# A change to a kernel

A Trainium2 kernel in raw Bass. Each change is traced through the code before it is run; then its result is given, and at the end why.

## The inputs

From the reference program:

~~~python
D_MODEL = 1024
BATCH = 1
SEQ = 256
DEPTH = 2
CHUNK = 64
Q_BLOCK = 128
RMS_EPS = 1e-6
D_FF = 2816
POOL_WINDOWS = (2, 4, 8, 16)
POOL_GROUP = D_MODEL // 8
POOL_WIDTH = POOL_GROUP * len(POOL_WINDOWS)
FOX_HEADS = 8
FOX_HEAD_DIM = D_MODEL // (2 * FOX_HEADS)
FOX_WIDTH = FOX_HEADS * FOX_HEAD_DIM
AB_IN = POOL_WIDTH + 3 * FOX_WIDTH + FOX_HEADS
AB_MIX = POOL_WIDTH + FOX_WIDTH
MLA_HEADS = 16
MLA_NOPE = 64
MLA_ROPE = 32
MLA_V = 64
MLA_Q_LORA = 256
MLA_KV_LORA = 128
MLA_IN = MLA_Q_LORA + MLA_KV_LORA + MLA_ROPE
ROPE_THETA = 10000.0
N_EVEN = (DEPTH + 1) // 2
N_ODD = DEPTH // 2
N_A_LAYERS = DEPTH // 2
N_B_LAYERS = DEPTH - N_A_LAYERS
EPS = 1e-6
NEG = -1e30
M_HEADS = 8
M_DV = D_MODEL // M_HEADS
M_DQK = M_DV // 2
M_CHUNK = 64
N_QH = 16
N_KVH = 4
HEAD_DIM = 64
CMP_BLOCK = 32
CMP_STRIDE = 16
CMP_HIDDEN = 256
SEL_BLOCK = 64
SEL_TOPK = 16
WINDOW = 512
Q_BLOCK_2 = 64
FORCE_SCORE = 1e4
_drawn_inputs = setup_inputs
def setup_inputs(seed=0):
    out = dict(first_inputs(seed))
    for name, value in second_inputs(seed + 1).items():
        if name != "x":
            out[name + "_2"] = value
    return out
def setup_inputs(seed=0):
    import zlib
    import numpy as np
    out = dict(_drawn_inputs(seed))
    spreads = {}
    factors = {'mla_q_norm': 6.131,
     'mla_kv_norm': 4.02,
     'ffn_norm_2': 3.245,
     'a_g_head_2': 5.45,
     'kv_norm_2': 8.0,
     'cmp_pe_2': 8.0,
     'k_norm_2': 8.0,
     'b_q_norm_2': 8.0}
    for name, (base, spread) in spreads.items():
        noise = np.random.default_rng([zlib.crc32(name.encode()), seed]).standard_normal(out[name].shape)
        drawn = base * np.exp(spread * noise) if base else spread * noise
        out[name] = __import__('jax').numpy.asarray(drawn.astype(out[name].dtype))
    for name, factor in factors.items():
        out[name] = (out[name] * factor).astype(out[name].dtype)
    return out
~~~

## The kernel

This version passes the check below. Parts that the changes do not touch are left out, as marked.

~~~python
from contextlib import ExitStack
import numpy as np
import concourse.bass as bass
from concourse import mybir
F32 = mybir.dt.float32
F32R = mybir.dt.float32r
I32 = mybir.dt.int32
ALU = mybir.AluOpType
ACT = mybir.ActivationFunctionType
AX = mybir.AxisListType
P = 128
S = 256
NT = S // P
D = 1024
KC = D // P
F = 2816
EPS = 1e-6
NEG = -1e30
FOX_H, FOX_D = 8, 64
MLA_H, NOPE, ROPE, MLA_V = 16, 64, 32, 64
QK = NOPE + ROPE
Q_LORA, KV_LORA = 256, 128
MLA_IN = Q_LORA + KV_LORA + ROPE
ML_H, ML_DK, ML_DV = 8, 64, 128
NQ, NKV, HD = 16, 4, 64
CMP_BLOCK, CMP_STRIDE, CMP_HID = 32, 16, 256
NCMP = (S - CMP_BLOCK) // CMP_STRIDE + 1
# ... lines 28 to 30 left out
ARENA = 8224
# ... lines 32 to 47 left out
        at, n = CONST[name]
# ... lines 49 to 53 left out
    for at, g in MASKS.values():
        mask = np.where(r[None, :] // g <= r[:, None] // g, 0.0, NEG)
# ... lines 56 to 69 left out
GAIN_ROWS = {}
# ... lines 71 to 80 left out
    return dict(src=src, cut=cut, half=half)
# ... lines 82 to 95 left out
    mla = [[rows(mi, 0, 4, 0, MLA_IN), rows(mi, 4, 4, 0, MLA_IN), wide(qb, 0, 1024)],
           [last_q, wide(kvb, 0, 2048), o(mo, 0)], [o(mo, 1), o(mo, 2), o(mo, 3)]]
# ... lines 98 to 104 left out
    c1 = lambda kind, half: rows(w1[kind], 8 * half, 8, 0, CMP_HID)
# ... lines 106 to 114 left out
UNITS = {"fox": 3 * FOX_H // 4, "mla": 3 * MLA_H // 4, "nsa": NKV * NSA_GROUP}
BASE = {"fox": 0, "mla": UNITS["fox"], "nsa": UNITS["fox"] + UNITS["mla"]}
class Stream:
    def __init__(self, units):
        self.first, self.blocks, self.odd = {}, [], set()
# ... lines 120 to 126 left out
        self.count, self.slot_last, self.landing, self.raw_last, self.done = {}, {}, {}, {}, {}
# ... lines 128 to 185 left out
SMALL = {"fox_f": (0, FOX_H), "ml_if": (64, 2 * ML_H), "nsa_g": (192, 3 * NQ)}
NSMALL = 192 + 8 * 48
def blocks_program(nc, W, out):
# ... lines 189 to 193 left out
    with ctx:
        def sb(name, shape, dt=F32):
            return ctx.enter_context(nc.sbuf_tensor(name, shape, dt))
        def sem(name):
            return ctx.enter_context(nc.semaphore(name))
# ... lines 199 to 203 left out
        xh = sb("xh", [P, KC, S], F32R)
        xl = sb("xl", [P, KC, S], F32R)
        mh = sb("mh", [P, KC, S], F32R)
        ml = sb("ml", [P, KC, S], F32R)
# ... lines 208 to 214 left out
        arena = sb("arena", [P, ARENA])
# ... lines 216 to 219 left out
        A = [ctx.enter_context(nc.psum_tensor(f"A{i}", [P, 512], F32)) for i in range(4)]
        G = [ctx.enter_context(nc.psum_tensor(f"G{i}", [P, 512], F32)) for i in range(2)]
        X = [ctx.enter_context(nc.psum_tensor(f"X{i}", [P, 512], F32)) for i in range(2)]
        TB = [G[0], G[1], X[0], X[1]]
        NB = [A[0], A[2], A[1], A[3]]
        GB = [[G[0], G[1]], [X[0], X[1]]]
        def cut(buf, at, *shape):
            n = int(np.prod(shape))
            flat = buf[:, at:at + n]
            if len(shape) == 1:
                return flat
            names = "abcd"[:len(shape)]
            return flat.rearrange(f"p ({' '.join(names)}) -> p {' '.join(names)}", **dict(zip(names, shape)))
# ... lines 233 to 235 left out
        ident, tri = cst("ident"), cst("tri")
        ident_r = const_r[:, 0:P]
        pick_r = const_r[:, P:P + 8]
        masks_r = {name: const_r[:, P + 8 + 5 * P * i:P + 8 + 5 * P * (i + 1)] for i, name in enumerate(MASKS)}
        def gcol(name, i):
            at = GAIN_ROWS[name][0] + i
            return gain[:, at:at + 1]
        _st = [0]
        def stat(*shape):
            at = _st[0]
            _st[0] += int(np.prod(shape))
            assert _st[0] <= 208, _st[0]
            return cut(st, at, *shape)
        yf = y[:].rearrange("p t n -> p (t n)")
        mhf, mlf = mh[:].rearrange("p c n -> p (c n)"), ml[:].rearrange("p c n -> p (c n)")
        sumsq, meansq, rstd, rstd2 = stat(2), stat(2), stat(2), stat(2)
# ... lines 252 to 258 left out
        x_landed = [sem(f"x_landed{t}") for t in range(NT)]
        masks_landed = sem("masks_landed")
        const_landed, rows_landed, small_landed, w2_landed = (sem("const_landed"), sem("rows_landed"),
                                                              sem("small_landed"), sem("w2_landed"))
        gfin_landed = sem("gfin_landed")
        gain0_landed, gain0_turned = sem("gain0_landed"), sem("gain0_turned")
        rows_turned, gain_ready = sem("rows_turned"), sem("gain_ready")
        small_hi, small_ready = sem("small_hi"), sem("small_ready")
        raw_landed = [[sem(f"raw{p}{u}_landed") for u in KINDS] for p in (0, 1)]
        hi_done = [sem(f"hi{u}_done") for u in KINDS]
        lo_done = [sem(f"lo{u}_done") for u in KINDS]
        used = [sem(f"used{u}") for u in KINDS]
        h_ready, sq_done, ms_ready, rstd_ready = sem("h_ready"), sem("sq_done"), sem("ms_ready"), sem("rstd_ready")
        turned = sem("turned")
        xhi_done, xlo_done, acc_done = sem("xhi_done"), sem("xlo_done"), sem("acc_done")
        sig_ready, gated_done, hid_done = sem("sig_ready"), sem("gated_done"), sem("hid_done")
        hid_turned, hidh_done, hidl_done = sem("hid_turned"), sem("hidh_done"), sem("hidl_done")
        stored = sem("stored")
        tlin_out, small_done, row_out = sem("tlin_out"), sem("small_done"), sem("row_out")
        small_sum, small_out = sem("small_sum"), sem("small_out")
# ... lines 279 to 286 stand in the diff
        ev = {}
        def event(name):
            if name not in ev:
                ev[name] = sem(name)
            return ev[name]
        T0 = stream.first
# ... lines 293 to 299 left out
        fox = dict(u=cut(arena, 0, 4, UP), s1=cut(arena, 1088, 4, UP), s2=cut(arena, 2176, 4, UP),
                   q=(xl[:, 0:4, :], xl[:, 4:KC, :]), q_in=cut(arena, 3264, 4, S), k_in=cut(arena, 4288, 4, S),
                   k=([x[:].rearrange("p a (b s) -> p (a b) s", b=2) for x in (hidh, hidl)],
                      [mh[:, 4:KC, :], ml[:, 4:KC, :]]),
                   v=cut(arena, 5312, NT, FOX_H, HD + 1),
                   pw=cut(arena, 6352, 4, P), diff=cut(arena, 6864, 4, S), o=cut(yf, 1024, NT, FOX_H * HD),
                   z=cut(yf, 0, 16), e=cut(yf, 16, 16), logf=cut(yf, 32, 16), nz=cut(yf, 64, 16),
                   fix=cut(yf, 512, 64), bf=stat(FOX_H))
# ... lines 308 to 314 stand in the diff
                   t1=cut(work, 0, 16, 16), t2=cut(work, 256, 16, 16), pos=stat(2), posi=stat(2))
        mls = dict(q=cut(arena, 0, 4, S), k=cut(arena, 1024, 4, S), v=cut(arena, 2048, NT, ML_H, ML_DV + 1),
                   og=cut(arena, 4112, KC, S), o=cut(arena, 6160, NT, ML_H, ML_DV + 1),
                   z=cut(yf, 0, NT, 16), F=cut(yf, 32, NT, 8), e=cut(yf, 48, NT, 8), logf=cut(yf, 64, NT, 8),
                   nz=cut(yf, 80, NT, 8), R=cut(yf, 96, NT, 8), den=cut(yf, 112, NT, 8),
                   ssq=cut(yf, 128, NT, 8), a=cut(yf, 144, NT, 8), b=cut(yf, 160, NT, 8), c=cut(yf, 176, NT, 8),
                   d=cut(yf, 192, NT, 8), m=cut(yf, 208, NT, 8), top=cut(yf, 512, 2, P + S), li=cut(yf, 1280, S),
                   bif=stat(2 * ML_H), junk=cut(work, 1792, P), sc=cut(yf, 512, 4, S))
        nsa = dict(kS=cut(arena, 0, NKV, S), kW=cut(arena, 1024, NKV, S), kC=cut(arena, 2048, NKV, CP),
# ... lines 324 to 330 left out
                   ss=cut(st, pair_at, 32), ms=cut(st, pair_at + 32, 32), rs=stat(32))
# ... lines 332 to 341 left out
        def half_views(tile, u):
# ... lines 343 to 354 left out
            if u == 2 and block in stream.odd:
                hi, lo = mhf[:, t * n:(t + 1) * n], mlf[:, t * n:(t + 1) * n]
            else:
                hi, lo = wh[:, t, u, 0:n], wl[:, t, u, 0:n]
            return (r, *(x.rearrange("p (c n) -> p c n", c=shape[0]) for x in (hi, lo)))
        def prepare_hi(tile, u, turn=None):
            if tile >= stream.tiles or not stream.real(tile, u):
                return
            r, hi, _ = half_views(tile, u)
# ... lines 364 to 368 left out
            nc.scalar.activation(hi, r, ACT.Copy).then_inc(hi_done[u], 1)
        def prepare_lo(tile, u, turn=None):
            if tile >= stream.tiles or not stream.real(tile, u):
                return
            r, hi, lo = half_views(tile, u)
            at = 0 if turn is None else turn
            nc.vector.wait_ge(hi_done[u], n_of[tile, u] + 4 * at)
            nc.vector.tensor_tensor(lo, r, hi.bitcast(F32), ALU.subtract).then_inc(lo_done[u], 1)
# ... lines 377 to 381 left out
        KV_C, KV_K = (A[2], A[3], G[0], G[1]), (G[0], G[1], A[1], A[3])
# ... lines 383 to 390 left out
                    (2, 0, "q", 2), (2, 1, "k", 0), (2, 2, "k", 2), (3, 0, "q", 3), (3, 1, "k", 1), (3, 2, "k", 3)],
            "mlstm": [(0, 0, "q", 0), (0, 1, "q", 2), (0, 2, "k", 0), (1, 0, "q", 1), (1, 1, "q", 3), (1, 2, "k", 1),
                      (2, 0, "k", 2), (3, 0, "k", 3), (4, 2, "og", 0), (5, 2, "og", 1), (6, 0, "og", 2),
                      (6, 1, "og", 4), (6, 2, "og", 6), (7, 0, "og", 3), (7, 1, "og", 5), (7, 2, "og", 7)],
# ... lines 395 to 405 stand in the diff
            "mlstm": [(2, 1, 0, 1, 0), (2, 2, 2, 1, 0), (3, 1, 1, 1, 0), (3, 2, 3, 1, 0), (4, 0, 4, 1, 0),
                      (4, 1, 6, 1, 0), (5, 0, 5, 1, 0), (5, 1, 7, 1, 0)],
            "kv": [(0, 0, 0, 2, 0), (1, 0, 2, 2, 0), (0, 1, 4, 2, 0), (1, 1, 6, 2, 0), (0, 2, 0, 2, 1), (1, 2, 2, 2, 1),
                   (2, 0, 4, 2, 1), (3, 0, 6, 2, 1), (2, 1, 0, 2, 2), (3, 1, 2, 2, 2), (2, 2, 4, 2, 2),
# ... lines 410 to 413 left out
        def unit_of(name, n):
            if name == "nsa":
                kvg, j = n // NSA_GROUP, n % NSA_GROUP
                heads = (4 * kvg + j,) if j < 4 else (4 * kvg + 2 * (j - 4), 4 * kvg + 2 * (j - 4) + 1)
                return 1 if j < 4 else 0, heads
            at, j = n // 3 * 4, n % 3
            return (1, (at + 2 * j, at + 2 * j + 1)) if j < 2 else (0, tuple(range(at, at + 4)))
# ... lines 421 to 426 left out
        def wait_half(eng, name, tile, u):
            by, n = done_at[T0[name] + tile, u]
            eng.wait_ge(used[by], n)
# ... lines 430 to 435 stand in the diff
                wait_half(eng, "mla", *MLA_B[q // 2][:2])
            else:
                eng.wait_ge(event("mla_b_done"), q + 1 - sum(ends[:q]))
        block = ctx.enter_context(nc.Block())
        @block.sync
        def _(sp):
# ... lines 442 to 444 left out
            def load(block_no, u, src, turn=None):
# ... lines 446 to 448 left out
                sp.dma_start(raw_view(block_no, u), src).then_inc(raw_landed[block_no % 2][u], 16)
            def ffn_block(gate, up, down, base, b, turn=None):
                c0 = 256 * b if turn is None else 512 * turn + 256 * b
# ... lines 452 to 454 left out
            def late_loads():
                sp.dma_start(masks_in, W["const"][:, NCONST:]).then_inc(masks_landed, 16)
                at = 0
                for name in list(GAIN_ROWS)[1:]:
                    first, n = GAIN_ROWS[name]
                    if name in ("k_norm_2", "b_q_norm_2"):
                        for d in (0, HD):
                            sp.dma_start(rows_in[first:first + n, d:d + HD], W[name]).then_inc(rows_landed, 16)
                            at += 16
                    else:
                        src = W[name]
                        if len(src.shape) == 1:
                            src = src.rearrange("(r p) -> r p", p=P)
                        elif src.shape[1] != P:
                            src = src.rearrange("a (r p) -> (a r) p", p=P)
                        sp.dma_start(rows_in[first:first + n, 0:P], src).then_inc(rows_landed, 16)
# ... lines 471 to 502 left out
        def _(pool):
            def row(dram, n):
                return dram.rearrange("(a n) -> a n", a=1).to_broadcast([P, n])
            def small_loads():
                for name, src in (("fox_f", W["ab_w_in"][:, 2048:2056]), ("ml_if", W["a_w_in_2"][:, 2048:2064]),
                                  ("nsa_g", W["b_w_in_2"][:, NQ * HD:NQ * HD + 3 * NQ])):
                    c0, n = SMALL[name]
                    pool.dma_start(small_in[:, c0:c0 + KC * n].rearrange("p (c n) -> p c n", n=n),
                                   src.rearrange("(c p) n -> p c n", p=P)).then_inc(small_landed, 16)
# ... lines 512 to 521 left out
            def link(ins):
                chain[0] += 1
                ins.then_inc(pool_chain, 1)
                pool.wait_ge(pool_chain, chain[0])
# ... lines 526 to 544 left out
            for n, name in enumerate(NORMS):
# ... lines 546 to 556 left out
                if name == "mlstm":
                    for f in range(2):
                        part = slice(4 * f, 4 * f + 4)
# ... lines 560 to 566 left out
                if name == "nsa":
# ... lines 568 to 570 left out
                    for kvg in range(NKV):
                        if kvg >= 2:
                            pool.wait_ge(event("nsa_qd_turned"), 2 * kvg - 2)
                        for t in range(NT):
                            pool.wait_ge(event("nsa_q"), t + 1)
                            src = nsa["q"][:, t, S * kvg:S * (kvg + 1)].rearrange("p (h n) -> p h n", n=HD)
# ... lines 577 to 580 left out
        def _(pe):
# ... lines 582 to 720 left out
            def rows(name, entry, banks, seen, total, firsts=False):
                tile, u, c0, nch, g = entry
# ... lines 723 to 741 left out
            def small_sums(key, bank):
                c0, n = SMALL[key]
# ... lines 744 to 758 left out
            def w_out(name, between=None):
                def part(i, q):
# ... lines 761 to 765 left out
                def wait_part(i):
                    tile, u, c = WOUT[name][i]
                    pe.wait_ge(lo_done[u], n_of[T0[name] + tile, u])
                    pe.wait_ge(o_lo, o_count(name, c))
# ... lines 770 to 794 left out
            def whole_mask(name, t):
                at = 2 * P if t else 3 * P
                block = masks_r[name][:, at:at + (t + 1) * P]
                return block.unsqueeze(1).to_broadcast([P, 4 // (t + 1), (t + 1) * P])
            def turn(name, n):
                pe.wait_ge(unit_e, BASE[name] + n + 1)
# ... lines 801 to 803 left out
            def values(name, n, v_of):
                t, heads = unit_of(name, n)
                pe.wait_ge(unit_et, BASE[name] + n + 1)
                if n >= 2:
                    pe.wait_ge(unit_n, BASE[name] + n - 1)
                for l in range(4 // (t + 1)):
                    v = v_of(heads, l)
                    for kb in range(t + 1):
                        i = l * (t + 1) + kb
# ... lines 813 to 818 stand in the diff
                    pe.wait_ge(unit_e, BASE[name] + n - 1)
                w = (t + 1) * P
                mm(G[n % 2][:, :].rearrange("p (l s) -> p l s", s=w), ident_r, whole_mask(mask, t), start=True, stop=False)
                for l, h_ in enumerate(heads):
                    o = G[n % 2][:, l * w:(l + 1) * w]
                    if rows_of:
                        mm(o, pick_r[:, h_:h_ + 1].to_broadcast([P, P]), rows_of[:, 0:w], start=False, stop=False)
                    qh, ql, kh, kl = pairs(h_)
                    at = slice(t * P, (t + 1) * P)
                    last = mm3(o, qh[:, at], ql[:, at], kh[:, 0:w], kl[:, 0:w], False, l == len(heads) - 1)
                last.then_inc(unit_s, 1)
            def turn_out(name, o, first, chunks):
                if name == "nsa":
                    pe.wait_ge(event("nsa_oc_out"), NKV)
                else:
                    pe.wait_ge(unit_n, BASE[name] + UNITS[name])
                for b in range(chunks // 2):
# ... lines 836 to 840 left out
                    last.then_inc(o_turned, 1)
# ... lines 842 to 846 left out
            def fox_mixer():
# ... lines 848 to 870 left out
                pe.wait_ge(o_lo, 4)
                pe.wait_ge(row_out, 1)
                def pairs(h_):
                    c, odd = h_ // 2, h_ % 2
                    return fox["q"][0][:, c, :], fox["q"][1][:, c, :], fox["k"][0][odd][:, c, :], fox["k"][1][odd][:, c, :]
# ... lines 876 to 884 left out
            def running_sums(logf, by_token, by_head, done):
                if by_token is not None:
                    mm(by_token[:, 0:8], tri[:, 0:P], logf[:, 0, 0:8], start=True, stop=True)
                    mm(by_token[:, 8:16], tri[:, P:S], logf[:, 0, 0:8], start=True, stop=False)
                    mm(by_token[:, 8:16], tri[:, 0:P], logf[:, 1, 0:8], start=False, stop=True)
                for at in (0, 32):
                    mm(by_head[at:at + 8, 0:S], logf[:, 0, 0:8], tri, start=True, stop=False)
                    last = mm(by_head[at:at + 8, P:S], logf[:, 1, 0:8], tri[:, 0:P], start=False, stop=True)
                last.then_inc(done, 1)
            def mla_mixer():
# ... lines 895 to 909 stand in the diff
                    for i in range(NT):
                        q = 2 * g + i
                        if q >= 4:
                            pe.wait_ge(event("mla_b_out"), q - 3)
                        for j in range(nch):
                            tok, col = slice(i * P, (i + 1) * P), slice(512 * w0, 512 * (w0 + 1))
                            last = mm3(A[q % 4][:, :], cTh[:, c0 + j, tok], cTl[:, c0 + j, tok], sh[:, j, col],
# ... lines 917 to 920 left out
                            last.then_inc(event("mla_b_done"), 1)
                pe.wait_ge(event("mla_b_out"), 14)
                pe.wait_ge(event("mla_roped"), 1)
# ... lines 924 to 944 stand in the diff
                    if n >= 1:
                        values("mla", n - 1, lambda heads, l: mla["v"][:, :, heads[l], :])
                turn_out("mla", mla["o"], 0, KC)
# ... lines 948 to 1176 left out
        def _(act):
            A_ = nc.scalar.activation
            chain = [0]
            def link(ins):
                chain[0] += 1
                ins.then_inc(act_chain, 1)
                act.wait_ge(act_chain, chain[0])
# ... lines 1184 to 1187 left out
            def prep(name, tile, kinds=KINDS):
                for u in kinds:
                    prepare_hi(T0[name] + tile, u)
# ... lines 1191 to 1268 left out
            def exponents(name, n):
# ... lines 1270 to 1277 left out
                last.then_inc(unit_e, 1)
            def turned_out(name, n):
                act.wait_ge(unit_t, BASE[name] + n + 1)
                if n >= 2:
                    act.wait_ge(unit_pv, BASE[name] + n - 1)
                A_(probs_t[:, n % 2, :], X[n % 2][:, :], ACT.Copy).then_inc(unit_et, 1)
            def split_out(name, chunks):
                for n, c in enumerate(x for x in CHUNKS if x < chunks):
                    act.wait_ge(o_turned, TURNED_BEFORE[name] + c // 2 + 1)
                    if c % 2:
                        act.wait_ge(o_lo, o_count(name, c - 1 + KC - chunks))
                    A_(mh[:, c + KC - chunks, :], TB[c // 2][:, c % 2 * S:(c % 2 + 1) * S], ACT.Copy).then_inc(o_hi, 1)
            act.wait_ge(gain0_turned, 1)
            A_(gain[:, 0:FIRST_GAINS], X[0][:, 0:FIRST_GAINS], ACT.Copy).then_inc(gain_ready, 1)
            act.wait_ge(gain_ready, 1)
            def small_weights():
# ... lines 1294 to 1297 left out
                for i, name in enumerate(MASKS):
                    src, dst = masks_in[:, 3 * P * i:3 * P * (i + 1)], masks_r[name]
# ... lines 1300 to 1307 left out
                A_(pe_col[:], X[0][:, P:P + 32], ACT.Copy).then_inc(gain_ready, 1)
                act.wait_ge(small_landed, SMALL_COUNT)
                for i, (c0, n) in enumerate(SMALL.values()):
                    A_(small_h[:, c0:c0 + KC * n], small_in[:, c0:c0 + KC * n], ACT.Copy).then_inc(small_hi, 1)
            def fox_mixer():
                start("fox")
                factor_out(1)
                def split_keys(b):
                    act.wait_ge(tlin_out, (9, 12)[b])
                    for odd in range(2):
                        last = A_(fox["k"][0][odd][:, b::2, :], fox["k_in"][:, b::2, :], ACT.Copy,
                                  scale=cst("halves")[:, odd:odd + 1])
# ... lines 1320 to 1337 left out
                for t in range(NT):
                    last = A_(fox["v"][:, t, :, 0:HD], A[t][:, :].rearrange("p (h n) -> p h n", n=HD), ACT.Copy,
                              scale=rstd[:, t:t + 1])
                last.then_inc(row_out, 1)
                for g in range(4):
                    act.wait_ge(event("fox_pooled"), g + 1)
                    A_(mh[:, g, :], TB[g][:, 0:S], ACT.Copy, scale=gcol("pool_scale", g)).then_inc(o_hi, 1)
# ... lines 1345 to 1350 left out
                prep("fox", 6, (2,))
                prep("fox", 7, (2,))
                prep("fox", 8, (0, 1))
                prep("fox", 9, (0, 1))
# ... lines 1355 to 1363 stand in the diff
                        A_(mla["cn"][:, t, c0:c1], mla["cin"][:, t, c0:c1], ACT.Square,
                           accum_out=mla["ss"][:, t, i:i + 1]).then_inc(event("mla_sq"), 1)
# ... lines 1366 to 1381 stand in the diff
                            q = 2 * g + t
                            h0 = 4 * (g - 3)
                            wait_latent(act, q)
# ... lines 1385 to 1412 stand in the diff
                prep("mla", 4, (2,))
                prep("mla", 5, (1, 2))
                prep("mla", 6, (0, 1))
                prep("mla", 7, (0, 1))
            def mlstm_mixer():
# ... lines 1418 to 1429 left out
                for tile in range(2, 8):
                    prep("mlstm", tile + 2)
                    if tile == 5:
                        wait_rows(act, "mlstm")
                        for t in range(NT):
                            for n in range(2):
                                last = A_(mls["v"][:, t, 4 * n:4 * n + 4, 0:ML_DV],
                                          A[2 * t + n][:, :].rearrange("p (h n) -> p h n", n=ML_DV), ACT.Copy,
                                          scale=rstd[:, t:t + 1])
# ... lines 1439 to 1442 left out
                A_(mls["b"], mls["m"], ACT.Exp, scale=-1.0).then_inc(event("ml_em"), 1)
# ... lines 1444 to 1463 left out
                for c in range(ML_H):
                    act.wait_ge(event("ml_mix"), c + 1)
                    A_(mh[:, c, :], mls["sc"][:, c % 4, :], ACT.Copy).then_inc(o_hi, 1)
# ... lines 1467 to 1470 left out
            def kv_stage():
# ... lines 1472 to 1482 left out
                def selected_out(br):
                    wait_rows(act, "kv", 1 + br)
                    v = (nsa["vS"], nsa["vW"])[br]
                    for t in range(NT):
                        bank, r = ((X, A)[br])[t], rstd[:, t:t + 1]
                        A_(nsa["ksw"][:, t, 4 * br:4 * br + 4, :], bank[:, 0:S].rearrange("p (g n) -> p g n", n=HD),
                           ACT.Copy, scale=r).then_inc(event("kv_ksw"), 1)
# ... lines 1490 to 1495 left out
                for b in range(4):
                    act.wait_ge(event("kv_c_turned"), b + 1)
                    src = KV_C[b][:, :].rearrange("p (g s) -> p g s", g=2)
# ... lines 1499 to 1510 left out
            def with_compress():
# ... lines 1512 to 1529 left out
                for b, bank in enumerate(KV_K):
# ... lines 1531 to 1534 left out
                    A_(dst, bank[:, :].rearrange("p (g s) -> p g s", g=2), ACT.Copy,
                       scale=k_gain[:, 1 + b // 2:2 + b // 2]).then_inc(event("kv_k_out"), 1)
# ... lines 1537 to 1554 left out
                A_(nsa["kC"][:, :, 0:NCMP], X[0][:, 448:508].rearrange("p (g c) -> p g c", g=NKV), ACT.Copy,
                   scale=k_gain[:, 0:1]).then_inc(event("kv_done"), 1)
# ... lines 1557 to 1614 left out
        def _(dve):
            V = nc.vector
            chain = [0]
            def link(ins):
                chain[0] += 1
                ins.then_inc(dve_chain, 1)
                dve.wait_ge(dve_chain, chain[0])
            def prep(name, tile, kinds=KINDS):
                for u in kinds:
                    prepare_lo(T0[name] + tile, u)
# ... lines 1625 to 1729 left out
            def low(dst, src, hi, done):
                return V.tensor_tensor(dst, src, hi.bitcast(F32), ALU.subtract).then_inc(done, 1)
            def maxima(name, n):
                dve.wait_ge(unit_s, BASE[name] + n + 1)
                count = 4 // (unit_of(name, n)[0] + 1)
                V.tensor_reduce(lane_max[:, n % 4, 0:count], G[n % 2][:, :].rearrange("p (l s) -> p l s", l=count), AX.X,
                                ALU.max, negate=True).then_inc(unit_m, 1)
            def divide(name, n, o):
                t, heads = unit_of(name, n)
# ... lines 1739 to 1744 left out
                part = o[:, t, HD * heads[0]:HD * (heads[-1] + 1)].rearrange("p (l n) -> p l n", n=HD)
# ... lines 1746 to 1770 left out
            def fox_mixer():
# ... lines 1772 to 1774 left out
                def split_keys(b):
                    dve.wait_ge(event("fox_qk_hi"), b + 1)
                    for odd in range(2):
                        hi, lo = (fox["k"][i][odd][:, b::2, :] for i in range(2))
# ... lines 1779 to 1806 left out
                for g in range(4):
                    dve.wait_ge(o_hi, g + 1)
                    V.scalar_tensor_tensor(ml[:, g, :], TB[g][:, 0:S], gcol("pool_scale", g),
                                           mh[:, g, :].bitcast(F32), ALU.mult, ALU.subtract
                                           ).then_inc(o_lo, 1)
# ... lines 1812 to 1822 left out
            def mla_mixer():
# ... lines 1824 to 1833 left out
                for off, dst in ((0.0, mla["rs_in"]), (0.25, mla["rc_in"])):
                    link(V.tensor_scalar(mla["turn"], mla["ang"], 1.0 / two_pi, off, ALU.mult, ALU.add))
                    link(V.tensor_scalar(mla["turn"], mla["turn"], big, big, ALU.add, ALU.subtract))
                    src = mla["ang"]
                    for c in parts:
                        link(V.scalar_tensor_tensor(dst, mla["turn"], -c, src, ALU.mult, ALU.add))
                        src = dst
                    if off:
                        link(V.tensor_scalar(dst, dst, np.pi / 2, None, ALU.add))
# ... lines 1843 to 1864 stand in the diff
                    link(V.tensor_tensor(t2, x2, sin, ALU.mult))
                    V.tensor_tensor(o1, x1, cos, ALU.mult)
                    link(V.tensor_tensor(o2, x2, cos, ALU.mult))
                    V.tensor_tensor(o1, o1, t2, ALU.subtract)
                    last = V.tensor_tensor(o2, o2, t1, ALU.add)
                    last.then_inc(done, 1) if done is not None else link(last)
                at = Q_LORA + KV_LORA
                cin, kr = mla["cin"], mla["kr"]
                rotate(cin[:, :, at:at + R2], cin[:, :, at + R2:at + ROPE], kr[:, :, 0:R2], kr[:, :, R2:ROPE],
                       mla["cos"], mla["sin"], mla["t1"][:, 0:NT, :], mla["t2"][:, 0:NT, :])
# ... lines 1875 to 1903 stand in the diff
                prep("mla", 4, (2,))
                prep("mla", 5, (1, 2))
                prep("mla", 6, (0, 1))
                prep("mla", 7, (0, 1))
                residual("mla", 1.0)
            def mlstm_mixer():
# ... lines 1910 to 1948 left out
                for n in range(8):
                    src, dst, back = top[:, n % 2, P:], top[:, 1 - n % 2, P:], top[:, n % 2, P - 2 ** n:P + S - 2 ** n]
# ... lines 1951 to 1969 left out
                def measure(f):
                    part = slice(4 * f, 4 * f + 4)
# ... lines 1972 to 1978 left out
                    V.tensor_scalar(a_[:, :, part], a_[:, :, part], 1.0 / ML_DV, EPS, ALU.mult, ALU.add).then_inc(event("ml_ms"), 1)
                def scale(f):
                    part = slice(4 * f, 4 * f + 4)
# ... lines 1982 to 2019 left out
            def kv_stage():
# ... lines 2021 to 2033 left out
                ss = nsa["ss"][:, 0:16].rearrange("p (t g) -> p t g", t=NT)
                def blocks(kind):
                    dve.wait_ge(event("kv_c_cols"), 4 if kind else 2)
                    for jh in range(2):
                        src = nsa["cT"][:, 4 * kind:4 * kind + 4, 16 * jh:16 * jh + CMP_STRIDE * NCMP]
                        src = src.rearrange("p g (c j e) -> p j g c e", c=NCMP, e=2)[:, :, :, :, 0]
# ... lines 2040 to 2066 left out
                V.tensor_scalar(nsa["ms"][:, 0:16], nsa["ss"][:, 0:16], 1.0 / HD, EPS, ALU.mult, ALU.add
                                ).then_inc(mx_ready, 1)
# ... lines 2069 to 2079 left out
                    V.tensor_tensor(dup[:, :, d, :], k, wide(nsa["rs"][:, 0:16].unsqueeze(2), 16, HD), ALU.mult
                                    ).then_inc(event("kv_dup"), 1)
# ... lines 2082 to 2090 left out
                V.tensor_scalar(nsa["ms"][0:60, 16:17], nsa["ss"][0:60, 16:17], 1.0 / HD, EPS, ALU.mult, ALU.add
                                ).then_inc(mx_ready, 1)
# ... lines 2093 to 2114 left out
                    link(V.tensor_reduce(rt(nsa["ss"], t), y[:, t, :].rearrange("p (r n) -> p r n", n=HD), AX.X, ALU.add))
                    V.tensor_scalar(rt(nsa["ms"], t), rt(nsa["ss"], t), 1.0 / HD, EPS, ALU.mult, ALU.add).then_inc(mx_ready, 1)
# ... lines 2117 to 2119 left out
                    V.tensor_tensor(q, q, wide(nsa["rs"][:, 16 * t:16 * t + 16].unsqueeze(2), NQ, HD), ALU.mult
                                    ).then_inc(event("nsa_q"), 1)
# ... lines 2122 to 2243 left out
~~~

## The check

Each version is built for the chip and then run in the instruction-level simulator with its race detector on. The run must end, and the outputs must be finite and agree with the reference within bounds. A version can fail by a data race, a semaphore race, a deadlock, NaN or inf, wrong values, a read of memory that it has not written, or a refusal by the build. The simulator fills memory that was never written with NaN and refuses most reads of bytes that still belong to an earlier tile. The race detector takes semaphore waits and drains, with what follows from them, as order. Queue order serves between TensorE's matmuls and transposes, except in the row-tile case below; on another engine it does not order a compute instruction's write after an earlier compute instruction's read, whatever the distance. It also counts as data races, when nothing orders them, two engines on one PSUM bank and 32-partition quadrant, reads included; two matmuls from different row tiles of one tiling mode into one bank and quadrant; and two Pool instructions in which different Q7 cores both read or both write the same 16 partitions, the cores being counted from each operand's start partition. A wait on an engine's compute instruction covers its earlier compute instructions. Most reads of SBUF or PSUM bytes last written under another tensor's name are refused, padding included.

## Change 1, to the kernel above

~~~diff
--- before.py
+++ after.py
@@ -279,8 +279,8 @@
         dve_chain, act_chain, pool_chain = sem("dve_chain"), sem("act_chain"), sem("pool_chain")
         st_ready, e_done, w_done, pv_done, o_out = (sem("st_ready"), sem("e_done"), sem("w_done"), sem("pv_done"),
                                                     sem("o_out"))
-        o_turned, o_hi, o_lo, qk_turned, qk_hi, qk_lo = (sem("o_turned"), sem("o_hi"), sem("o_lo"), sem("qk_turned"),
-                                                         sem("qk_hi"), sem("qk_lo"))
+        o_turned, o_hi, o_lo, qk_turned, qk_out_a, qk_out_v = (sem("o_turned"), sem("o_hi"), sem("o_lo"), sem("qk_turned"),
+                                                               sem("qk_out_a"), sem("qk_out_v"))
         mx_ready, mx_pow = sem("mx_ready"), sem("mx_pow")
         unit_s, unit_m, unit_e, unit_t = sem("unit_s"), sem("unit_m"), sem("unit_e"), sem("unit_t")
         unit_et, unit_pv, unit_n = sem("unit_et"), sem("unit_pv"), sem("unit_n")
@@ -308,7 +308,7 @@
         mla = dict(q=cut(arena, 0, NT, MLA_H * QK), k=cut(arena, 3072, NT, MLA_H * QK),
                    v=cut(arena, 6144, NT, MLA_H, MLA_V + 1),
                    cin=cut(yf, 0, NT, MLA_IN), cn=cut(yf, 832, NT, Q_LORA + KV_LORA),
-                   qk=((xh, xl), (mh, ml)), o=y[:],
+                   o=cut(arena, 0, NT, MLA_H * QK)[:, :, 0:MLA_H * MLA_V], eps=stat(NT), rq=stat(NT),
                    cos=cut(st, pair_at, NT, 16), sin=cut(st, pair_at + 32, NT, 16), ss=stat(NT, 2), ms=stat(NT, 2), rs=stat(NT, 2),
                    rs_in=cut(yf, 1600, NT, 16), rc_in=cut(yf, 1632, NT, 16), ang=cut(yf, 1664, NT, 16),
                    turn=cut(yf, 1696, NT, 16), kr=cut(yf, 1760, NT, ROPE),
@@ -395,11 +395,12 @@
         }
         MLA_B = [(0, 2, 0, 0, 2), (1, 2, 0, 0, 2), (2, 0, 0, 0, 2),
                  (2, 1, 0, 2, 1), (2, 1, 1, 2, 1), (3, 1, 0, 2, 1), (3, 1, 1, 2, 1)]
+        MLA_C = (X[0], X[1], A[3])
         def MLA_TURNS(n):
             if n < 0:
-                return (6 + 2 * n + 2, 2)
-            at = 4 * (n // 3 + 2) + (n % 3)
-            return (at, (1, 1, 2)[n % 3]) if at < MLA_H else (0, 0)
+                return (4, 2) if n == -2 else (0, 0)
+            at = 6 + 4 * (n // 3) + (0, 2, 3)[n % 3]
+            return (at, (2, 1, 1)[n % 3]) if at < MLA_H else (0, 0)
         ROWS = {
             "fox": [(4, 0, 0, 2, 0), (4, 1, 4, 2, 0), (5, 0, 2, 2, 0), (5, 1, 6, 2, 0)],
             "mla": [(0, 0, 0, 2, 0), (1, 0, 2, 2, 0), (0, 1, 4, 2, 0), (1, 1, 6, 2, 0)],
@@ -430,6 +431,13 @@
         def wait_rows(eng, name, g=0):
             tile, u = [e[:2] for e in ROWS[name] if e[4] == g][-1]
             wait_half(eng, name, tile, u)
+        def wait_head(eng, i):
+            eng.wait_ge((qk_out_v, qk_out_a)[i % 2], i // 2 + 1)
+        def head_at(i):
+            s = i % 6
+            if s < 4:
+                return yf[0:QK, 2 * S * s:2 * S * (s + 1)].rearrange("p (a s) -> p a s", a=2)
+            return mla["k"][0:QK, :, S * (s - 4):S * (s - 3)]
         def wait_latent(eng, q):
             ends = [(g < 3 or w0 == 1) and i == 1 for g, (_, _, w0, _, _) in enumerate(MLA_B) for i in range(NT)]
             if ends[q]:
@@ -813,6 +821,17 @@
                         last = mm(A[n % 2][:, (HD + 1) * l:(HD + 1) * (l + 1)], probs_t[:, n % 2, i * P:(i + 1) * P],
                                   v[:, kb, :], start=kb == 0, stop=kb == t)
                 last.then_inc(unit_pv, 1)
+            def scores_full(name, n, mask, pairs):
+                t, heads = unit_of(name, n)
+                if n >= 2:
+                    pe.wait_ge(unit_e, BASE[name] + n - 1)
+                w = (t + 1) * P
+                mm(G[n % 2][:, :].rearrange("p (l s) -> p l s", s=w), ident_r, whole_mask(mask, t), start=True, stop=False)
+                for l, h_ in enumerate(heads):
+                    q, k = pairs(h_)
+                    last = mm(G[n % 2][:, l * w:(l + 1) * w], q[:, t * P:(t + 1) * P], k[:, 0:w], start=False,
+                              stop=l == len(heads) - 1)
+                last.then_inc(unit_s, 1)
             def scores3(name, n, mask, pairs, rows_of=None):
                 t, heads = unit_of(name, n)
                 if n >= 2:
@@ -895,15 +914,15 @@
                 seen = [0]
                 for e in ROWS["mla"]:
                     rows("mla", e, [[[G[0]], [G[1]]]], seen, KC, True)
-                pe.wait_ge(event("mla_cn"), 2)
+                pe.wait_ge(event("mla_cin"), 2)
                 for c in range(3):
                     for t in range(NT):
-                        last = nc.tensor.transpose(TB[c][:, t * P:(t + 1) * P],
-                                                   mla["cn"][:, t, c * P:(c + 1) * P], ident)
+                        last = nc.tensor.transpose(MLA_C[c][:, t * P:(t + 1) * P],
+                                                   mla["cin"][:, t, c * P:(c + 1) * P], ident)
                     last.then_inc(event("mla_c_turned"), 1)
                 cTh, cTl = (b[:, 0:3 * S].rearrange("p (c s) -> p c s", c=3) for b in (mhf, mlf))
-                pe.wait_ge(event("mla_c_lo"), 3)
                 for g, (tile, u, w0, c0, nch) in enumerate(MLA_B):
+                    pe.wait_ge(event("mla_c_lo"), 3 if g else 2)
                     t = T0["mla"] + tile
                     _, sh, sl = half_views(t, u)
                     pe.wait_ge(lo_done[u], n_of[t, u])
@@ -924,21 +943,22 @@
                 def turn_heads(first, count):
                     for i in range(first, first + count):
                         if i >= 2:
-                            pe.wait_ge(qk_lo, i - 1)
+                            wait_head(pe, i - 2)
                         for b, src in enumerate((mla["q"], mla["q"], mla["k"], mla["k"])):
                             last = nc.tensor.transpose(A[2 + i % 2][0:QK, b * P:(b + 1) * P],
                                                        src[:, b % 2, QK * i:QK * (i + 1)], ident)
                         last.then_inc(qk_turned, 1)
                 def pairs(h_):
-                    hi, lo = mla["qk"][h_ // 4 % 2]
-                    q, k = 2 * (h_ % 4), 2 * (h_ % 4) + 1
-                    return hi[0:QK, q, :], lo[0:QK, q, :], hi[0:QK, k, :], lo[0:QK, k, :]
+                    part = head_at(h_)
+                    return part[:, 0, :], part[:, 1, :]
                 turn_heads(0, 4)
                 for n in range(-2, UNITS["mla"] + 1):
                     if n + 2 < UNITS["mla"]:
-                        if n % 3 == 1:
-                            pe.wait_ge(qk_lo, 4 * ((n + 2) // 3) + 4)
-                        scores3("mla", n + 2, "chunk64", pairs)
+                        if (n + 2) % 3 < 2:
+                            at = 4 * ((n + 2) // 3) + 2 * ((n + 2) % 3)
+                            wait_head(pe, at)
+                            wait_head(pe, at + 1)
+                        scores_full("mla", n + 2, "chunk64", pairs)
                     turn_heads(*MLA_TURNS(n))
                     if 0 <= n < UNITS["mla"]:
                         turn("mla", n)
@@ -1355,9 +1375,17 @@
             def mla_mixer():
                 start("mla")
                 prep("mla", 2, (0, 1))
+                at = Q_LORA + KV_LORA
                 wait_rows(act, "mla")
                 for t in range(NT):
-                    A_(mla["cin"][:, t, :], G[t][:, 0:MLA_IN], ACT.Copy, scale=rstd[:, t:t + 1]).then_inc(event("mla_cin"), 1)
+                    A_(mla["cin"][:, t, 0:at], G[t][:, 0:at], ACT.Copy).then_inc(event("mla_cin"), 1)
+                for t in range(NT):
+                    last = A_(mla["cin"][:, t, at:MLA_IN], G[t][:, at:MLA_IN], ACT.Copy, scale=rstd[:, t:t + 1])
+                last.then_inc(event("mla_rope_in"), 1)
+                for c in range(3):
+                    act.wait_ge(event("mla_c_turned"), c + 1)
+                    g = gcol("mla_q_norm", c) if c < 2 else gcol("mla_kv_norm", 0)
+                    A_(mhf[:, c * S:(c + 1) * S], MLA_C[c][:, 0:S], ACT.Copy, scale=g).then_inc(event("mla_c_hi"), 1)
                 act.wait_ge(event("mla_cin"), 2)
                 for t in range(NT):
                     for i, (c0, c1) in enumerate(((0, Q_LORA), (Q_LORA, Q_LORA + KV_LORA))):
@@ -1366,16 +1394,14 @@
                 act.wait_ge(event("mla_ang"), 2)
                 A_(mla["sin"], mla["rs_in"], ACT.Sin).then_inc(event("mla_cs"), 1)
                 A_(mla["cos"], mla["rc_in"], ACT.Sin).then_inc(event("mla_cs"), 1)
-                for c in range(3):
-                    act.wait_ge(event("mla_c_turned"), c + 1)
-                    g = gcol("mla_q_norm", c) if c < 2 else gcol("mla_kv_norm", 0)
-                    A_(mhf[:, c * S:(c + 1) * S], TB[c][:, 0:S], ACT.Copy, scale=g).then_inc(event("mla_c_hi"), 1)
+                prep("mla", 3, (1,))
+                act.wait_ge(event("mla_rq"), 1)
                 for g in range(7):
                     if g < 3:
                         for t in range(NT):
                             q = 2 * g + t
                             wait_latent(act, q)
-                            A_(mla["q"][:, t, 512 * g:512 * (g + 1)], A[q % 4][:, :], ACT.Copy, scale=QK ** -0.5
+                            A_(mla["q"][:, t, 512 * g:512 * (g + 1)], A[q % 4][:, :], ACT.Copy, scale=mla["rq"][:, t:t + 1]
                                ).then_inc(event("mla_b_out"), 1)
                     else:
                         for t in range(NT):
@@ -1385,28 +1411,29 @@
                             src = A[q % 4][:, :].rearrange("p (h n) -> p h n", h=4)
                             k = mla["k"][:, t, :].rearrange("p (h n) -> p h n", n=QK)[:, h0:h0 + 4, 0:NOPE]
                             v = mla["v"][:, t, h0:h0 + 4, 0:MLA_V]
-                            A_(k, src[:, :, 0:NOPE], ACT.Copy)
-                            A_(v, src[:, :, NOPE:], ACT.Copy).then_inc(event("mla_b_out"), 1)
-                    if g == 0:
+                            r = mla["rs"][:, t, 1:2]
+                            A_(k, src[:, :, 0:NOPE], ACT.Copy, scale=r)
+                            A_(v, src[:, :, NOPE:], ACT.Copy, scale=r).then_inc(event("mla_b_out"), 1)
+                    if g == 1:
                         prep("mla", 2, (2,))
-                        prep("mla", 3)
                     if g == 3:
+                        prep("mla", 3, (2,))
+                    if g == 4:
                         prep("mla", 4, (0,))
-                    if g == 5:
-                        prep("mla", 4, (1,))
-                        prep("mla", 5, (0,))
-                act.wait_ge(event("mla_roped"), 1)
-                def heads_hi(first, count):
+                prep("mla", 4, (1,))
+                prep("mla", 5, (0,))
+                A_(mla["eps"][:, 0:1], mla["eps"][:, 1:2], ACT.Exp)
+                def heads_out(first, count):
                     for i in range(first, first + count):
-                        act.wait_ge(qk_turned, i + 1)
-                        at = 2 * (i % 4)
-                        A_(mla["qk"][i // 4 % 2][0][0:QK, at:at + 2, :],
-                           A[2 + i % 2][0:QK, :].rearrange("p (a s) -> p a s", a=2), ACT.Copy).then_inc(qk_hi, 1)
-                heads_hi(0, 4)
+                        if i % 2:
+                            act.wait_ge(qk_turned, i + 1)
+                            A_(head_at(i),
+                               A[2 + i % 2][0:QK, :].rearrange("p (a s) -> p a s", a=2), ACT.Copy).then_inc(qk_out_a, 1)
+                heads_out(0, 4)
                 for n in range(-2, UNITS["mla"]):
                     if 0 <= n + 1 < UNITS["mla"]:
                         exponents("mla", n + 1)
-                    heads_hi(*MLA_TURNS(n))
+                    heads_out(*MLA_TURNS(n))
                     if n >= 0:
                         turned_out("mla", n)
                 split_out("mla", KC)
@@ -1843,22 +1870,21 @@
                     V.tensor_scalar(dst, dst, -3.1415925, 3.1415925, ALU.max, ALU.min).then_inc(event("mla_ang"), 1)
                     dve.wait_ge(event("mla_ang"), 1 if off == 0.0 else 2)
                 dve.wait_ge(event("mla_sq"), 4)
+                link(V.tensor_scalar(mla["eps"], meansq, EPS, None, ALU.mult))
                 for i, n in enumerate((Q_LORA, KV_LORA)):
-                    last = V.tensor_scalar(mla["ms"][:, :, i], mla["ss"][:, :, i], 1.0 / n, EPS, ALU.mult, ALU.add)
+                    last = V.scalar_tensor_tensor(mla["ms"][:, :, i], mla["ss"][:, :, i], 1.0 / n, mla["eps"], ALU.mult, ALU.add)
                 last.then_inc(mx_ready, 1)
-                dve.wait_ge(mx_pow, 1)
-                for t in range(NT):
-                    for i, (c0, c1) in enumerate(((0, Q_LORA), (Q_LORA, Q_LORA + KV_LORA))):
-                        last = V.tensor_scalar(mla["cn"][:, t, c0:c1], mla["cin"][:, t, c0:c1], mla["rs"][:, t, i:i + 1],
-                                               None, ALU.mult)
-                    last.then_inc(event("mla_cn"), 1)
                 for c in range(3):
                     g = gcol("mla_q_norm", c) if c < 2 else gcol("mla_kv_norm", 0)
                     dve.wait_ge(event("mla_c_hi"), c + 1)
-                    V.scalar_tensor_tensor(mlf[:, c * S:(c + 1) * S], TB[c][:, 0:S], g,
+                    V.scalar_tensor_tensor(mlf[:, c * S:(c + 1) * S], MLA_C[c][:, 0:S], g,
                                            mhf[:, c * S:(c + 1) * S].bitcast(F32), ALU.mult, ALU.subtract
                                            ).then_inc(event("mla_c_lo"), 1)
+                dve.wait_ge(mx_pow, 1)
+                V.tensor_scalar(mla["rq"], mla["rs"][:, :, 0], QK ** -0.5, None, ALU.mult).then_inc(event("mla_rq"), 1)
+                prep("mla", 3, (1,))
                 dve.wait_ge(event("mla_cs"), 2)
+                dve.wait_ge(event("mla_rope_in"), 1)
                 R2 = ROPE // 2
                 def rotate(x1, x2, o1, o2, cos, sin, t1, t2, done=None):
                     V.tensor_tensor(t1, x1, sin, ALU.mult)
@@ -1875,29 +1901,28 @@
                 for t in range(NT):
                     k = mla["k"][:, t, :].rearrange("p (h n) -> p h n", n=QK)[:, :, NOPE:QK]
                     last = V.tensor_copy(k, wide(kr[:, t, :].unsqueeze(1), MLA_H, ROPE))
-                prep("mla", 2, (2,))
-                prep("mla", 3)
-                prep("mla", 4, (0,))
-                dve.wait_ge(event("mla_b_out"), 6)
                 for t in range(NT):
+                    dve.wait_ge(event("mla_b_out"), 5 + t)
                     q = mla["q"][:, t, :].rearrange("p (h n) -> p h n", n=QK)
                     x1, x2 = q[:, :, NOPE:NOPE + R2], q[:, :, NOPE + R2:QK]
                     rotate(x1, x2, x1, x2, wide(mla["cos"][:, t, :].unsqueeze(1), MLA_H, R2),
                            wide(mla["sin"][:, t, :].unsqueeze(1), MLA_H, R2), mla["t1"], mla["t2"],
                            event("mla_roped") if t == NT - 1 else None)
-                prep("mla", 4, (1,))
+                prep("mla", 2, (2,))
+                prep("mla", 3, (2,))
+                prep("mla", 4, (0, 1))
                 prep("mla", 5, (0,))
-                def heads_lo(first, count):
+                def heads_out(first, count):
                     for i in range(first, first + count):
-                        dve.wait_ge(qk_hi, i + 1)
-                        at = 2 * (i % 4)
-                        hi, lo = (x[0:QK, at:at + 2, :] for x in mla["qk"][i // 4 % 2])
-                        low(lo, A[2 + i % 2][0:QK, :].rearrange("p (a s) -> p a s", a=2), hi, qk_lo)
-                heads_lo(0, 4)
+                        if i % 2 == 0:
+                            dve.wait_ge(qk_turned, i + 1)
+                            V.tensor_copy(head_at(i),
+                                          A[2 + i % 2][0:QK, :].rearrange("p (a s) -> p a s", a=2)).then_inc(qk_out_v, 1)
+                heads_out(0, 4)
                 for n in range(-2, UNITS["mla"] + 1):
                     if n + 2 < UNITS["mla"]:
                         maxima("mla", n + 2)
-                    heads_lo(*MLA_TURNS(n))
+                    heads_out(*MLA_TURNS(n))
                     if n >= 1:
                         divide("mla", n - 1, mla["o"])
                 split_out("mla", KC)
~~~

### Trace

1. Hunks in order.
 - `qk_hi`/`qk_lo` become `qk_out_a`/`qk_out_v`.
 - `mla["o"]` moves from `y` onto the q part of `arena`; `eps` and `rq` are two new `stat(NT)`.
 - `MLA_C = (X[0], X[1], A[3])` and a new `MLA_TURNS`.
 - `wait_head` and `head_at` are new: six slots, four in `yf`, two in `mla["k"]`.
 - `scores_full` is one fp32 matmul per head in G.
 - PE transposes raw `cin`; group 0 waits `mla_c_lo` 2, later groups 3.
 - PE turns and score waits use `wait_head`.
 - ACT copies latents unscaled, the rope part by `rstd`, scales q by `rq` and k/v by `rs`, moves preps, and adds an Exp on `eps`.
 - DVE folds `meansq` into `ms`, forms `rq`, moves preps, and rotates q per token tile.

2. Algebra. With c' the unscaled latent, c = c'·rstd. If `meansq` is mean plus EPS and rstd is its inverse root, c/sqrt(mean(c²)+EPS) = c'/sqrt(mean(c'²)+EPS·meansq). `mla["eps"]` is `meansq`·EPS, added to ss/n, so `rs` is the right factor for c'. The factor is per token, and tokens are the output partitions of the second projection. So `scale=mla["rq"][:, t:t + 1]` and `scale=r` may be applied after it. `rq` carries QK^-0.5 once. The rope part of `cin` still gets `rstd`. The lines that write `meansq` are left out; its name and its place beside `rstd` support this reading.

3. Is `eps` ordered? `link(...)` closes write then read on DVE. The older `meansq` write reaches DVE through rstd, ACT and `mla_sq` 4. Operands are [P,2] against `ss[:, :, i]`, also [P,2]. ACT's Exp writes `eps[:, 0:1]` after waiting `mla_rq` 1. DVE increments that after its `eps` readers, so they are covered. Its input column 1 was written, and the result goes nowhere else.

4. Banks of the latent turn. PE writes X[0], X[1], A[3]; ACT reads each after `mla_c_turned`, DVE after `mla_c_hi`, so the two readers of one bank are in sequence. Group 0 projects q=0,1 into A[0], A[1] with chunks 0 and 1, which `mla_c_lo` 2 covers. The first new write of A[3] is q=3 in group 1, after `mla_c_lo` 3. Group 3 needs chunk 2, which is also covered. G[0]/G[1] keep the rope columns until `mla_rope_in`; DVE waits that before `mla_roped`, and PE waits `mla_roped` before the first scores. Some of the earlier fox readers of X[1] and A[3] lie in lines left out; the row matmuls follow the fox output and its residual.

5. Removed waits. `mla_cn` is gone on both printed sides, and PE reads `cin` after `mla_cin` 2. `cn` now serves only as Square's destination. ACT lost its own `mla_roped` wait: does ACT write `yf` too soon? `heads_out` waits `qk_turned`, raised by PE after `mla_roped` and `mla_b_out` 14. So cin, kr, rs_in and the angle buffers have no pending reader when slots 0..3 cover columns 0..2047.

6. Projection counts. `mla_b_out` rises once per q in 0..5 and once per q in 6..13: 14 in all. The q columns of token tile 0 finish at counts 1, 3, 5 and of tile 1 at 2, 4, 6, so waiting `5 + t` is exact. The two rotations share t1/t2. For t=0 `done` is None and `link(last)` orders the reuse.

7. Preps. ACT does (3,1) before `mla_rq`; DVE raises `mla_rq` before its own (3,1), so no cycle forms. (2,2) on ACT follows group 1, whose predecessor (0,2) was used in group 0. (3,2) follows group 3, with (1,2) used in group 1. (4,0) follows group 4, after (2,0) in group 2; (4,1) comes after the whole loop. DVE places (3,1) ahead of the q waits, so groups 5 and 6 can get their low half. `prep("mla", 3)` formerly also named u=0. `MLA_B` has no (3,0), and `last_q` supplies 512 columns of two chunks, one half. Whether `stream.real(3,0)` is false stands in lines left out; the single consumer fits that.

8. Turns by hand. Before the loop heads 0..3. n=-2 gives 4,5; n=-1 none; n=0 gives 6,7; n=1: 8; n=2: 9; n=3: 10,11; n=4: 12; n=5: 13; n=6: 14,15; n=7 starts at 16, so nothing. Each head appears once. Head i goes to A[2+i%2], and PE waits head i-2. Even heads are read by DVE, odd by ACT, so the two never share a bank.

9. Slot reuse. Head 6 takes slot 0. Head 0 is last read by unit 2, issued at n=0 before `turn_heads(6, 2)`, and `qk_turned` 7 covers it. Heads 8 and 9 reuse slots 2 and 3 after unit 2. Heads 10,11 reuse 4,5 after unit 5, issued at n=3 just before. Head 12 at n=4 follows unit 5; 14,15 at n=6 follow unit 8, the last reader of 8,9. The slot's parity equals the head's, and `wait_head` orders the earlier write as well.

10. Slots 4 and 5 lie on `mla["k"]` columns 0..255 and 256..511. Head 4's copy waits `qk_turned` 5, and columns 0..255 hold source heads 0..2. Head 5's copy waits 6, and columns to 511 reach only into head 5 (480..575). Later source heads 6 and up start at 576, so none is damaged.

11. `o` on q: unit heads up to h write columns below 64(h+1), inside q heads 0..h, already turned. `divide` follows `unit_pv`, hence those transposes. Both views are the `arena` tensor. Could a Pool write for a later stage hit `o` before `turn_out`? Those lines are left out.

12. Progress and readiness. Unit 3 waits heads 4,5, copied at n=-2. Unit 4 at n=2 waits 6,7, turned at n=0; DVE does maxima(2) first, and scores(2) precede the turn. Unit 4 needs exponents(2), which ACT performs at n=1. Unit 6 at n=4 waits 8,9 from n=1,2; unit 7 waits 10,11 from n=3; unit 10 at n=8 waits 14,15 from n=6. Third units reuse heads already waited for. No wait points forward.

13. `scores_full`: K=96 from partition 0, width 256 or 128, output within one 2 KiB bank. The mask matmul starts the bank and heads accumulate with start=False, the rule the Trainium skill's PSUM page gives. Fp32 operands are at least as accurate as the old split. ACT and DVE write SBUF fp32, legal for both.

14. Weighing. No printed line yields a race, cycle or wrong value. The riskiest new access is the head slots over live k columns, closed by `qk_turned` i+1 with turns preceding copies. The `stat` total against 208 grows by four and cannot be formed; Pool's timing against `o` is the other unseen risk. The forecast is a pass.

Verdict before the run: it passes the check (chance of passing: 79 in 100).

### Result

The version passed the check.

## Why change 1 passed

A near version failed with a data race:

~~~text
PsumBankConflict: PSUM bank conflict (core 0): PE WRITE(A0) and the earlier DVE READ(A0) both use PSUM bank 0, partitions 0-31, and nothing orders them: the earlier instruction is DVE instruction #577 and engine PE is only synchronized with DVE instructions through #576.
[cut]
~~~

From that version to this one:

~~~diff
--- before.py
+++ after.py
@@ -396,5 +396,5 @@
         MLA_B = [(0, 2, 0, 0, 2), (1, 2, 0, 0, 2), (2, 0, 0, 0, 2),
                  (2, 1, 0, 2, 1), (2, 1, 1, 2, 1), (3, 1, 0, 2, 1), (3, 1, 1, 2, 1)]
-        MLA_C = (X[0], X[1], A[0])
+        MLA_C = (X[0], X[1], A[3])
         def MLA_TURNS(n):
             if n < 0:
@@ -923,5 +923,5 @@
                 cTh, cTl = (b[:, 0:3 * S].rearrange("p (c s) -> p c s", c=3) for b in (mhf, mlf))
                 for g, (tile, u, w0, c0, nch) in enumerate(MLA_B):
-                    pe.wait_ge(event("mla_c_lo"), 2 if g < 3 else 3)
+                    pe.wait_ge(event("mla_c_lo"), 3 if g else 2)
                     t = T0["mla"] + tile
                     _, sh, sl = half_views(t, u)
@@ -1395,5 +1395,5 @@
                 A_(mla["sin"], mla["rs_in"], ACT.Sin).then_inc(event("mla_cs"), 1)
                 A_(mla["cos"], mla["rc_in"], ACT.Sin).then_inc(event("mla_cs"), 1)
-                prep("mla", 5, (0,))
+                prep("mla", 3, (1,))
                 act.wait_ge(event("mla_rq"), 1)
                 for g in range(7):
@@ -1415,9 +1415,12 @@
                             A_(k, src[:, :, 0:NOPE], ACT.Copy, scale=r)
                             A_(v, src[:, :, NOPE:], ACT.Copy, scale=r).then_inc(event("mla_b_out"), 1)
-                    if g == 0:
-                        prep("mla", 3, (1,))
-                prep("mla", 2, (2,))
-                prep("mla", 3, (2,))
-                prep("mla", 4, (0, 1))
+                    if g == 1:
+                        prep("mla", 2, (2,))
+                    if g == 3:
+                        prep("mla", 3, (2,))
+                    if g == 4:
+                        prep("mla", 4, (0,))
+                prep("mla", 4, (1,))
+                prep("mla", 5, (0,))
                 A_(mla["eps"][:, 0:1], mla["eps"][:, 1:2], ACT.Exp)
                 def heads_out(first, count):
@@ -1880,5 +1883,4 @@
                 dve.wait_ge(mx_pow, 1)
                 V.tensor_scalar(mla["rq"], mla["rs"][:, :, 0], QK ** -0.5, None, ALU.mult).then_inc(event("mla_rq"), 1)
-                prep("mla", 5, (0,))
                 prep("mla", 3, (1,))
                 dve.wait_ge(event("mla_cs"), 2)
@@ -1910,4 +1912,5 @@
                 prep("mla", 3, (2,))
                 prep("mla", 4, (0, 1))
+                prep("mla", 5, (0,))
                 def heads_out(first, count):
                     for i in range(first, first + count):
~~~

The weakest place is the third latent bank. PE turns chunk 2 into `MLA_C[2]`, ACT reads it after `mla_c_turned`, and DVE reads it last, in the subtraction that raises `mla_c_lo` to 3. Group 0 of the projection needs only chunks 0 and 1, so it starts after `mla_c_lo` 2, while that third read may still run.

In the near version `MLA_C[2]` was `A[0]` and groups 0 to 2 waited only for 2. Query 0 writes `A[q % 4]`, which is `A[0]`. The message reports PE WRITE(A0) against DVE READ(A0), with PE synchronised one DVE instruction short. It does not name the source lines; that #577 is the third low subtraction is likely.

Here group 0 writes `A[0]` and `A[1]`, and the chunk sits in `A[3]`. Its first overwrite is q=3 in group 1, behind `pe.wait_ge(event("mla_c_lo"), 3 if g else 2)`. Both edits matter: with `A[3]` and the old wait of 2, q=3 would probably have met the same read (not run).

The deciding rule is the check's: two engines on one PSUM bank and quadrant need an order. The Trainium skill's PSUM page gives the same hazard for the chip. The head slots and turn schedule also hold in the printed lines, and so do the scale factors if `meansq` is what step 2 takes it to be.

The trace in hindsight. The forecast was right. Step 4 decided it: it put group 0 in `A[0]` and `A[1]`, found q=3 as the first write of `A[3]`, and tied it to `mla_c_lo` 3. Recounted: 6+8 gives 14 `mla_b_out`; the turns are 4,5 / 6,7 / 8 / 9 / 10,11 / 12 / 13 / 14,15; source head 5 spans columns 480 to 575. Left-out lines carried `meansq` in step 2, some of the earlier fox readers in step 4, `stream.real(3,0)` in step 7, Pool's timing against `o` in step 11 and the `stat` total in step 14. The pass settles these for the simulator and build only.

To carry over. When a staging value moves to another PSUM bank and a wait is relaxed for the first consumers, find the first later write to that bank and check that its wait covers the last reader of the staged value, not only the data the consumer needs.
